# A change to a kernel

A Trainium2 kernel in raw Bass. Each change is traced through the code before it is run; then its result is given, and at the end why.

## The inputs

From the reference program:

~~~python
D_MODEL = 1024
BATCH = 1
SEQ = 256
DEPTH = 1
CTX_LEN = 256
GRID_W = 64
GDN_HEADS = 8
GDN_DK = 64
GDN_DV = 64
SSD_HEADS = 8
SSD_HEADDIM = 64
SSD_GROUPS = 2
SSD_STATE = 128
CONV_W = 5
CHUNK = 64
N_EXPERTS = 32
TOP_K = 4
D_EXPERT = 1024
SWIGLU_LIMIT = 7.0
SWIGLU_ALPHA = 1.702
MOE_BLOCK = 256
EPS = 1e-6
GDN_QK = GDN_HEADS * GDN_DK
GDN_V = GDN_HEADS * GDN_DV
GDN_CONV_CH = 2 * GDN_QK + GDN_V
GDN_COLS = GDN_CONV_CH + GDN_V + 4 * GDN_HEADS
SSD_INNER = SSD_HEADS * SSD_HEADDIM
SSD_BC = SSD_GROUPS * SSD_STATE
SSD_CONV_CH = SSD_INNER + 2 * SSD_BC
SSD_COLS = SSD_CONV_CH + SSD_INNER + 2 * SSD_HEADS
IN_COLS = GDN_COLS + SSD_COLS
D_MIX = GDN_V + SSD_INNER
kernel_name = "hybrid_gdn_ssd_moe_diffusion_layer"
~~~

The reference program's inputs, by name, type and shape:

~~~text
x: float32 [1, 256, 1024]
c: float32 [1, 1024]
ctx: float32 [1, 256, 1024]
c_ctx: float32 [1024]
w_ada: float32 [1, 1024, 6144]
b_ada: float32 [1, 6144]
norm_pre_mix: float32 [1, 1024]
norm_post_mix: float32 [1, 1024]
norm_pre_ffn: float32 [1, 1024]
norm_post_ffn: float32 [1, 1024]
w_in: float32 [1, 1024, 3632]
gdn_conv_w: float32 [1, 5, 1536]
gdn_A_log: float32 [1, 2, 8]
gdn_dt_bias: float32 [1, 2, 8]
gdn_norm_w: float32 [1, 64]
ssd_conv_w: float32 [1, 5, 1024]
ssd_conv_b: float32 [1, 1024]
ssd_A_log: float32 [1, 2, 8]
ssd_dt_bias: float32 [1, 2, 8]
ssd_D: float32 [1, 8]
ssd_norm_w: float32 [1, 512]
w_out: float32 [1, 1024, 1024]
w_router: float32 [1, 1024, 32]
b_router: float32 [1, 32]
w_gate: float32 [1, 32, 1024, 1024]
b_gate: float32 [1, 32, 1024]
w_up: float32 [1, 32, 1024, 1024]
b_up: float32 [1, 32, 1024]
w_down: float32 [1, 32, 1024, 1024]
b_down: float32 [1, 32, 1024]
~~~

## The kernel

This version passes the check below. Parts that the changes do not touch are left out, as marked.

~~~python
from contextlib import ExitStack
import concourse.bass as bass
from concourse import mybir
F32 = mybir.dt.float32
BF16 = mybir.dt.bfloat16
I32 = mybir.dt.int32
ALU = mybir.AluOpType
ACT = mybir.ActivationFunctionType
AX = mybir.AxisListType
P = 128
D = 1024
KT = D // P
CTX = SEQ = 256
ROWS, GRID_W = 4, 64
H = 8
C = 64
NT = 4
# ... lines 18 to 28 left out
FM = ([("k", i, True) for i in range(4)] + [("q", i, False) for i in range(4)]
# ... lines 30 to 32 left out
NKQ = 8
TURNED = []
for _i in range(NKQ, NFM):
    if FM[_i][0] in ("v", "xs", "b"):
# ... lines 37 to 43 stand in the diff
    for name, n in (("ident", 128), ("pick", 2), ("eps", 1), ("lnq", 1), ("zero", 1),
                    ("tri", 256), ("neg", 256), ("same", 128), ("row", 256),
# ... lines 46 to 65 left out
    def mark(self, *step):
        self.n += 1
        if step:
            key = (self.name,) + step
            assert self.book.new.get(key, (self.sem_name,))[0] == self.sem_name, step
            self.book.new[key] = (self.sem_name, self.n)
        return self.sem, 1
    def own(self):
        return self.sem, self.n if self.turn is None else self.turn * self.per + self.n
    def at(self, who, *step, back=0):
        name, value = self.book.old.get((who,) + step) or self.book.new.get((who,) + step) or (f"{who}_dry", 1)
        assert self.book.dry or (who,) + step in self.book.old, (who, step)
        if name in self.book.per_old:
            value = (self.turn - back) * self.book.per_old[name] + value
        return self.sems(name), value
# ... lines 81 to 87 left out
def view(ap, *dims):
    names = "abcdef"[:len(dims)]
    if len(dims) == 1:
        return ap
    return ap.rearrange(f"p ({' '.join(names)}) -> p {' '.join(names)}",
                        **{n: d for n, d in zip(names[:-1], dims[:-1])})
def lay_out_sbuf():
    at = {}
    def put(base, *items):
        for name, n in items:
            assert name not in at
            at[name] = (base, n)
            base += n
        assert base <= ARENA, (base, items)
        return base
    keep = put(0, ("const", NCONST), ("x", 2 * D), ("rows", 4 * D), ("cols", 8 + 20 * 5 + 8),
# ... lines 104 to 115 stand in the diff
    put(CONSTS["qmask"][0] + 256 * LEVELS.index(32), ("negc", 128), ("negs", 128))
    put(at["x"][0], ("tmp", 1024), ("Ysym", 512), ("Z8", 256), ("Y8", 256))
# ... lines 118 to 128 left out
def layer_program(nc, book, x, ctx, consts, cc, b_ada, w_ada, wfm, wz, wsm, cols, small, wrow, w_out, w_router,
                  w_gate, w_up, w_down, b_gate, b_up, b_down, out):
    stack = ExitStack()
    with stack:
        arena = stack.enter_context(nc.sbuf_tensor("arena", [P, ARENA], F32))
        intab = stack.enter_context(nc.sbuf_tensor("intab", [1, 96], I32))
        ps = [stack.enter_context(nc.psum_tensor(f"bank{i}", [P, 512], F32))[:, :] for i in range(8)]
# ... lines 136 to 140 left out
        def area(name, lo=0, n=None):
            base, size = AT[name]
            n = size - lo if n is None else n
            assert lo + n <= size, name
            return arena[:, base + lo:base + lo + n]
        def const(name, lo=0, n=None):
            base, size = CONSTS[name]
            return area("const", base + lo, size - lo if n is None else n)
# ... lines 149 to 151 left out
        negc, negs = view(area("negc"), 2, C), view(area("negs"), 2, C)
        eye64, eye32, group = area("eye64"), area("eye32"), area("group")
        qmask = view(const("qmask"), 5, 2, 128)
        xin = view(area("x"), 2, D)
        rows = view(area("rows"), 4, D)
# ... lines 157 to 163 left out
        kT = view(area("kT"), 4, 512)
        qT = view(area("qT"), 4, 256)
# ... lines 166 to 171 left out
        xmT = view(area("xmT"), KT, 768)
        modp, modq = area("modp"), area("modq")
        ada = view(area("ada"), 2, KT, 512)
        win = view(area("win"), 3, KT, 128)
        xh = area("xh")
        def xh_of(t):
            return xh2 if t % 2 else xh
        pad = view(area("pad"), 2, 2, 260)
# ... lines 180 to 186 stand in the diff
        xt_bank = {2: (4, 5), 3: (6, 7), 0: (5, 7), 1: (0, 1)}
        z_bank = ((0, 1), (4, 6))
# ... lines 189 to 200 left out
        modc = gates(16, 2)
# ... lines 202 to 204 left out
        sm = gates(4, 48)
# ... lines 206 to 209 left out
        gA = gates(4, 32)
        Gc, gl, eG, ekd, egl = (gates(4, 32) for _ in range(5))
        wss = gates(4, 16)
        eglb = gates(2, 4, 32)
# ... lines 214 to 216 left out
        Gs = gates(4, 16)
# ... lines 218 to 220 left out
        DT = view(area("DT"), 4, H, C)
        MT = view(area("MT"), 2, 32, C)
        X0, XT0, Q = (view(area(n), 2, 16, 32) for n in ("X0", "XT0", "Q"))
        XTf = view(area("XTf"), 32, C)
        Xn, Tn = (view(area(n), 16, 32) for n in ("Xn", "Tn"))
        keG = view(area("keG"), 4, H, C)
        WT = [view(area("WT", 1024 * t, 1024) if t < 2 else area("kT", 1024 * (t - 2), 1024), 4, 2, 128) for t in range(NT)]
        attnT = view(area("attnT"), 2, 2, H, C)
        Z8, Y8 = (view(area(n), 4, 8, 8) for n in ("Z8", "Y8"))
        Z21, T1 = (view(area(n), 2, 8, 8) for n in ("Z21", "T1"))
        Ysym = view(area("Ysym"), 2, 16, 16)
        mX, mQ = (view(area(n), 2, 32) for n in ("mX", "mQ"))
        kdS, US = view(area("kdS"), 8, 512), view(area("US"), 8, 512)
# ... lines 234 to 244 stand in the diff
        mix = view(area("mix"), 2, D)
        yt = view(area("yt"), 4, 512)
# ... lines 247 to 313 left out
        def _(sp):
# ... lines 315 to 323 left out
            def load_ada(use):
                load(ada_sem[use] if use < 4 else f"ada{use % 2}", ada_of(use), w_ada_v[:, :, use * 512:use * 512 + 512])
# ... lines 326 to 347 left out
            def load_brow(which):
                load(f"brow{which}", brow[which], b_ada[:, D * (which + 2):D * (which + 3)].broadcast_to([P, D]))
# ... lines 350 to 365 stand in the diff
            barrier(sp, L, "proj")
            sp.wait_ge(*L.at("dve", "XT0", 1))
# ... lines 368 to 410 left out
        def _(pe):
# ... lines 412 to 534 left out
            def norms():
# ... lines 536 to 544 stand in the diff
                n = TURNED.index(i)
                pe.wait_ge(*(L.at("pool", "kT", i) if kind == "k" else L.at("act", "silu", i)))
                if n >= 2:
                    pe.wait_ge(*L.at("act", "turned", TURNED[n - 2]))
                src = kT[:, j] if kind == "k" else bT[:, j] if kind == "b" else conv[:, i % 2]
# ... lines 550 to 555 stand in the diff
                if i == 1:
# ... lines 557 to 566 left out
                if 4 < use <= 12:
                    pe.wait_ge(*L.at("act", "mod", use - 1))
                    if use > 5:
                        pe.wait_ge(*L.at("dve", "row", use - 2))
# ... lines 571 to 578 stand in the diff
            def unit(b, u):
# ... lines 580 to 608 stand in the diff
                    pe.wait_ge(*L.at("pool", "eye32"))
                    for d in range(2):
                        mm(ps[2 + d], ident, eye32.unsqueeze(1).broadcast_to([P, 16, 32]), start=True, stop=False)
                else:
                    pe.wait_ge(*L.at("pool", "unit", 7))
                    pe.wait_ge(*L.at("act", "XTd", 0))
                pe.wait_ge(*L.at("dve", "X0", b))
                for d in range(2):
                    for u in range(16):
                        for i in range(4):
                            r = quarter(i)
                            last = mm(ps[p_bank[b] + d][r, 32 * u:32 * u + 32], MT[r, b, 16 * d + u, 32 * (i % 2):32 * (i % 2) + 32],
                                      X0[r, d, u, :], start=b == 1, stop=b == 1 or u == 15)
                last.then_inc(*L.mark("P", b))
            def level_x(b):
                pe.wait_ge(*L.at("dve", "XT0", b))
                pe.wait_ge(*L.at("dve", "Q", b))
                for u in range(16):
                    for d in range(2):
                        for hh in range(2):
# ... lines 629 to 634 stand in the diff
                            r = quarter(i)
                            last = mm(ps[6 + d][r, 32 * u:32 * u + 32], Q[r, d, u, :], XT0[r, d, u, :], start=True, stop=True)
                last.then_inc(*L.mark("QX", b))
# ... lines 638 to 660 left out
            def solved(b):
# ... lines 662 to 667 stand in the diff
                        pe.wait_ge(*L.at("act", "WT", t - 1))
                    for d in range(2):
                        for hp in range(4):
                            for par in range(2):
                                for half in range(2):
                                    r = slice(64 * half, 64 * half + 64)
                                    last = mm(ps[half][64 * par:64 * par + 64, 256 * d + 64 * hp:256 * d + 64 * hp + 64],
# ... lines 675 to 682 stand in the diff
                        for head in range(H):
# ... lines 684 to 711 left out
            def ssd_input(n, d):
# ... lines 713 to 717 left out
                for g in range(2):
# ... lines 719 to 738 stand in the diff
            level_p(1)
# ... lines 740 to 998 left out
        def _(act):
# ... lines 1000 to 1054 left out
            f(beta, sm[:, :, 0:16], ACT.Exp, scale=-1.0).then_inc(*L.mark("eb"))
            act.wait_ge(*L.at("dve", "absy"))
            f(tsp[:, 0], tsp[:, 0], ACT.Exp, scale=-1.0).then_inc(*L.mark("u"))
# ... lines 1058 to 1063 stand in the diff
                act.wait_ge(*L.at("dve", "conv", i))
                dst = {"k": kT, "q": qT, "b": bT, "c": cT}[kind][:, j] if kind in "kqbc" else conv[:, i % 2, 0:w]
                f(dst, conv[:, i % 2, 0:w], ACT.Silu).then_inc(*L.mark("silu", i))
# ... lines 1067 to 1072 left out
            for i in range(NFM + 1):
                if i < NFM:
# ... lines 1075 to 1078 left out
                    f(pad[:, i % 2, 0:w, 2:258], view(ps[i % 2][:, 0:256 * w], w, 256) if both
                      else ps[i % 2][:, 0:256].rearrange("p (a b) -> p a b", a=1), ACT.Copy).then_inc(*L.mark("pad", i))
                    if i <= NKQ + 1:
                        silu_of(i)
# ... lines 1083 to 1089 stand in the diff
                        f(norm_of(m), norm_of(m), ACT.Exp, scale=-0.5,
                          bias=const("lnq") if FM[m][0] == "q" else const("zero")).then_inc(*L.mark("rn", m))
# ... lines 1092 to 1100 left out
                if ADA_AT <= i < ADA_AT + 8:
                    use = i - ADA_AT + 4
                    act.wait_ge(*L.at("pe", "ada", use))
                    if use > 4:
                        act.wait_ge(*L.at("pe", "row", use - 1))
# ... lines 1106 to 1120 stand in the diff
                act.wait_ge(*L.at("pe", "QX", b))
                act.wait_ge(*L.at("pool", "XTf"))
                for d in range(1 if b else 2):
                    for i in range(4):
                        r = quarter(i)
                        f(XTf[r, 16 * d:16 * d + 16, 32 * (i % 2):32 * (i % 2) + 32], view(ps[6 + d][r, :], 16, 32), ACT.Copy).then_inc(*L.mark("XTd", b))
                act.wait_ge(*L.at("pe", "T", b))
                f(Tn, view(ps[4 + b][:, :], 16, 32), ACT.Copy, scale=-1.0).then_inc(*L.mark("Tn", b))
                act.wait_ge(*L.at("pe", "XTo", b))
                for hh, d in ((0, 0), (0, 1), (1, 0), (1, 1)) if b == 0 else ((0, 0), (0, 1)):
                    r = quarter(2 * hh + d)
                    f(XTf[r, 16 * d:16 * d + 16, 32 - 32 * d:64 - 32 * d], view(ps[4 + b][r, :], 16, 32), ACT.Copy).then_inc(*L.mark("XTo", b))
# ... lines 1133 to 1153 left out
            def ssd_weigh(t, d):
                act.wait_ge(*L.at("pool", "wss"))
                act.wait_ge(*L.at("pe", "W", 3))
                for head in range(H):
# ... lines 1158 to 1164 stand in the diff
            inverses(1)
            ssd_decay(0)
# ... lines 1167 to 1288 left out
        def _(dve):
# ... lines 1290 to 1329 left out
            v.tensor_tensor(newt[:, 1, :], area("sc", 0, 16), newt[:, 0, :], ALU.mult).then_inc(*L.mark())
# ... lines 1331 to 1352 left out
                    v.tensor_scalar(xh_of(n), (xin if first else ctx_in)[:, n], tmp[:, 2 + n:3 + n], None, ALU.mult).then_inc(*L.mark("xh", first + n))
# ... lines 1354 to 1367 left out
                v.tensor_tensor(dst, src, bias_, ALU.add).then_inc(*L.mark("modc", half))
# ... lines 1369 to 1414 left out
                v.tensor_tensor(gA[:, t], sp_[:, t], nega, ALU.mult).then_inc(*L.mark("gA"))
# ... lines 1416 to 1434 left out
            def row_out(use):
# ... lines 1436 to 1441 left out
                v.tensor_tensor(b_, ps[7][:, :], b_, ALU.add).then_inc(*L.mark("row", use))
                if which != 1:
                    row = (0, 3, 1, 2)[which]
# ... lines 1445 to 1450 stand in the diff
                if ADA_AT < i <= ADA_AT + 8:
                    row_out(i - ADA_AT + 3)
                if i == 1:
# ... lines 1454 to 1460 left out
                    v.tensor_tensor(ekd, gl, Gc, ALU.subtract).then_inc(*L.mark("gl-G"))
                    dve.wait_ge(*L.at("act", "lnb"))
                    v.tensor_tensor(Gs, Gc[:, :, 0:16], lnb, ALU.add).then_inc(*L.mark("Gs"))
# ... lines 1464 to 1587 stand in the diff
            def ssd_rel(G):
# ... lines 1589 to 1636 left out
                        v.tensor_copy(nxt[:, 256 * d:256 * d + 256], ps[4 + d][:, 0:256]).then_inc(*L.mark("S", 1))
# ... lines 1638 to 1641 left out
                        v.tensor_tensor(nxt[:, c_], Se[:, n % 2, c_], ps[4 + d][:, 0:256], ALU.add).then_inc(*L.mark("S", n + 1))
# ... lines 1643 to 1650 left out
            O = view(area("O"), 2, 512)
# ... lines 1652 to 1907 left out
        def _(pool):
# ... lines 1909 to 1925 left out
                g_.tensor_copy(eye64[r], ident[r, 64 * half:64 * half + 64]).then_inc(*L.mark("eye64"))
# ... lines 1927 to 1949 left out
                g_.tensor_tensor(mX[:, d], mX[:, d], own[:, 2], ALU.subtract).then_inc(*L.mark("masks"))
# ... lines 1951 to 1956 left out
            for i in range(NKQ):
                kind, j, both = FM[i]
                dst = {"k": kT, "q": qT}[kind][:, j]
# ... lines 1960 to 1965 stand in the diff
            pool.wait_ge(*L.at("dve", "eglb"))
            for par in range(2):
                r = slice(64 * par, 64 * par + 64)
                for c_ in range(8):
# ... lines 1970 to 1990 stand in the diff
            L.stage("delta")
            def keg(G):
                t, d = divmod(G, 2)
                if G >= 4:
                    pool.wait_ge(*L.at("pe", "W", G // 2 - 2))
                pool.wait_ge(*L.own())
                g_.tensor_tensor(keG[:, G % 4], view(k_tm[:, t], H, C),
                                 eG[:, t, 8 * d:8 * d + 8].unsqueeze(2).broadcast_to([P, H, C]), ALU.mult).then_inc(*L.mark("keG", G))
            def unit_diagonal(G):
# ... lines 2000 to 2002 left out
                for half in range(2):
                    pool.wait_ge(*L.own())
                    g_.affine_select(out=u, in_=u, compare_op=ALU.not_equal, fill=1.0, base=-64 * half,
                                     pattern=[[0, H], [-1, C]], channel_multiplier=1).then_inc(*L.mark("unit", G))
            def last_decays(t):
                for d in range(2):
# ... lines 2009 to 2027 stand in the diff
                last_decays(t)
# ... lines 2029 to 2105 left out
    wsm = k_tiles(np.concatenate([w_in[:, 2048:2080], w_in[:, 2080 + 1536:2080 + 1552]], axis=1))
# ... lines 2107 to 2132 left out
    same = (p // C == q // C)
# ... lines 2134 to 2136 left out
    reach = [same & (p <= q), same & (p >= q)]
# ... lines 2138 to 2140 left out
    def level(n, d, c, s):
        if d:
            c, s = s, c
        block = (c // (2 * n) == s // (2 * n)) & (c % (2 * n) >= n) & (s % (2 * n) < n)
        return (c == s) * 1.0 - block
# ... lines 2146 to 2160 left out
~~~

## The check

Each version is built for the chip and then run in the instruction-level simulator with its race detector on. The run must end, and the outputs must be finite and agree with the reference within bounds. A version can fail by a data race, a semaphore race, a deadlock, NaN or inf, wrong values, a read of memory that it has not written, or a refusal by the build. The simulator fills memory that was never written with NaN and refuses most reads of bytes that still belong to an earlier tile.

## Change 1, to the kernel above

~~~diff
--- before.py
+++ after.py
@@ -37,7 +37,8 @@
         TURNED.append(_i)
     if NKQ + 2 <= _i < NKQ + 6:
         TURNED.append(_i - NKQ - 2)
-ADA_AT = 11
+ADA_AT = 3
+SOLVE_AT = 12
 CONSTS = {}
 def _const_layout():
     at = 0
@@ -104,12 +105,15 @@
                ("small", 720), ("gates", 2304))
     ops = put(keep, ("kT", 4 * 512), ("qT", 4 * 256), ("bT", 2 * 512), ("cT", 2 * 256), ("k_tm", 4 * 512),
               ("v_tm", 4 * 512), ("xs_tm", 4 * 512), ("b_tm", 4 * 256), ("z", 4 * 512))
-    put(ops, ("xmT", KT * 768), ("modp", 4 * 512), ("modq", 512), ("ada", 2 * 4096), ("win", 3 * 1024),
-        ("xh", D), ("pad", 2 * 520), ("conv", 2 * 512), ("nrm", 6 * 512), ("sc", 256), ("wsm", 384))
-    g = put(ops, ("MT", 2 * 2048), ("attnT", 2048))
+    g = put(ops, ("ada", 2 * 4096), ("modp", 4 * 512), ("modq", 512), ("nrm", 6 * 512), ("wsm", 384))
+    late = ops + 14336
+    assert g <= late
+    put(late, ("xmT", KT * 768), ("win", 3 * 1024), ("pad", 2 * 520), ("conv", 2 * 512), ("xh", D), ("sc", 256))
+    g = put(ops, ("MT", 2 * 2048), ("attnT", 2048), ("DT", 4 * 512))
     assert g == at["modp"][0]
-    g = put(g, ("DT", 4 * 512), ("X0", 1024), ("XT0", 1024), ("Q", 1024), ("XTf", 2048),
-            ("Xn", 512), ("Tn", 512), ("kdS", 4096), ("US", 4096), ("WT", 2048), ("keG", 4 * 512))
+    g = put(g, ("X0", 1024), ("XT0", 1024), ("Q", 1024), ("XTf", 2048), ("Xn", 512), ("Tn", 512))
+    assert g == late
+    put(g, ("kdS", 4096), ("US", 4096), ("WT", 2048), ("keG", 4 * 512))
     free = CONSTS["qmask"][0]
     free = put(free, ("Z21", 128), ("T1", 128), ("own", 96), ("mX", 64), ("mQ", 64), ("tric", 128), ("eye64", 64), ("eye32", 32), ("group", 4))
     assert free <= CONSTS["qmask"][0] + 256 * LEVELS.index(16)
@@ -180,7 +184,7 @@
         conv = view(area("conv"), 2, 512)
         nrm = area("nrm")
         xh2 = area("nrm", D, D)
-        brow = [xin[:, 0], rows[:, 3], xin[:, 1], area("nrm", 0, D)]
+        brow = [xin[:, 0], rows[:, 3], xin[:, 1], area("modp", 0, D)]
         ada_early = [arena[:, AT["kT"][0]:AT["kT"][0] + 4096], arena[:, AT["v_tm"][0]:AT["v_tm"][0] + 4096]]
         ada_bank = (0, 3, 1, 2)
         ada_sem = ("ada0", "ada2", "ada1", "ada3")
@@ -234,11 +238,12 @@
         S, Sx, Se = view(area("MT", 0, 2048), 4, 512), area("XT0", 0, 512), view(area("X0"), 2, 512)
         sM = DT
         tric = view(area("tric"), 2, C)
-        steps = view(area("ada", 0, 4096), 8, H, C)
-        g_bank = (0, 1, 4, 5, 0, 1, 4, 5)
+        steps = ([view(area("attnT", 512 * G, 512), H, C) for G in range(4)] + [view(area("Q", 512 * G, 512), H, C) for G in range(2)]
+                 + [view(area(n), H, C) for n in ("Xn", "Tn")])
+        g_bank = (6, 7, 6, 7, 0, 1, 4, 5)
         gram_bank = (2, 2, 6, 0)
         p_bank = (2, 6)
-        DTs = [DT[:, G] for G in range(4)] + [view(area("kdS", 512 * G, 512), H, C) for G in range(4)]
+        DTs = [DT[:, G] for G in range(4)] + [view(area("XTf", 512 * G, 512), H, C) for G in range(4)]
         xw = [view(area("MT", 2048, 2048), 2, 2, H, C), view(area("keG"), 2, 2, H, C)]
         SS = [view(area(n, lo, 1024), 2, 512) for n, lo in (("XTf", 0), ("XTf", 1024), ("k_tm", 0), ("k_tm", 1024))]
         SSt = view(area("Q"), 2, 512)
@@ -350,16 +355,18 @@
             sp.wait_ge(*L.at("dve", "xh", 3))
             for which in range(3):
                 load_brow(which)
+            sp.wait_ge(*L.at("pe", "modc", 3))
+            load_brow(3)
+            for use in (4, 5):
+                sp.wait_ge(*L.at("pe", "z", use - 4))
+                load_ada(use)
             for i in range(3, NFM):
                 sp.wait_ge(*L.at("pe", "fm", i - 3))
                 load(f"win{i % 3}", area("win", (i % 3) * 1024, 1024), wfm[i])
-                use = i - ADA_AT + 5
-                if 4 <= use < 12:
-                    sp.wait_ge(*(L.at("pe", "z", use - 4) if use < 6 else L.at("pe", "slot", use - 2)))
+                use = i - ADA_AT + 3
+                if 6 <= use < 12:
+                    sp.wait_ge(*L.at("pe", "slot", use - 2))
                     load_ada(use)
-                if i == NKQ + 6:
-                    sp.wait_ge(*L.at("pool", "kT", NKQ - 1))
-                    load_brow(3)
             L.stage("proj")
             sp.wait_ge(*L.own())
             sp.nop().then_inc(*L.mark("end", "proj"))
@@ -536,9 +543,9 @@
                 for i in range(NKQ):
                     w = 512 if FM[i][2] else 256
                     pe.wait_ge(*L.at("pool", "sq", i))
-                    if i >= 4:
-                        pe.wait_ge(*L.at("act", "ln", i - 4))
-                    bk = ps[(2, 7, 3, 6)[i % 4]]
+                    if i >= 2:
+                        pe.wait_ge(*L.at("act", "ln", i - 2))
+                    bk = ps[(2, 6)[i % 2]]
                     mm(bk[:, 0:w], const("same"), norm_of(i), start=True, stop=True).then_inc(*L.mark("ssq", i))
             def turn(i):
                 kind, j, both = FM[i]
@@ -550,6 +557,32 @@
                 for t in range(NT):
                     last = nc.tensor.transpose(ps[4 + n % 2][:, 128 * t:128 * t + 128], src[:, 128 * t:128 * t + 128], ident)
                 last.then_inc(*L.mark("turn", i))
+            def spread_decays(G):
+                pe.wait_ge(*L.at("pool", "steps", G))
+                if G == 0:
+                    pe.wait_ge(*L.at("dve", "eglb"))
+                    pe.wait_ge(*L.at("dve", "row", 11))
+                if G in (2, 3):
+                    pe.wait_ge(*L.at("dve", "rel", G - 2))
+                mm(ps[g_bank[G]], const("same"), steps[G].rearrange("p h c -> p (h c)"), start=True, stop=True).then_inc(*L.mark("Gb", G))
+            def gram(t):
+                if t == 3:
+                    pe.wait_ge(*L.at("dve", "rel", 5))
+                first = gram_bank[t]
+                for hp in range(4):
+                    for half in range(2):
+                        tokens = slice(128 * t + 64 * half, 128 * t + 64 * half + 64)
+                        r = slice(64 * half, 64 * half + 64)
+                        for par in range(2):
+                            k_ = kT[64 * par:64 * par + 64, hp, tokens]
+                            at_ = 64 * hp + (256 if t == 1 else 0)
+                            last = mm(ps[first + par][r, at_:at_ + 64], k_, k_, start=True, stop=True)
+                        if t >= 2:
+                            for par in range(2):
+                                k_ = kT[64 * par:64 * par + 64, hp, tokens]
+                                q_ = qT[64 * par:64 * par + 64, hp, 128 * (t - 2) + 64 * half:128 * (t - 2) + 64 * half + 64]
+                                last = mm(ps[first + par][r, 256 + 64 * hp:320 + 64 * hp], k_, q_, start=True, stop=True)
+                last.then_inc(*L.mark("gram", t))
             for i in range(NFM + 1):
                 if i < NFM:
                     fm(i)
@@ -571,8 +604,17 @@
                     mm(ps[7], const("rowb"), modq, start=True, stop=True).then_inc(*L.mark("row", use - 1))
                 if 4 <= use < 12:
                     if use == 4:
-                        pe.wait_ge(*L.at("act", "ln", NKQ - 1))
+                        pe.wait_ge(*L.at("act", "sm"))
                     ada_chunk(use, 3)
+                if i == SOLVE_AT:
+                    spread_decays(0)
+                    spread_decays(1)
+                if i == SOLVE_AT + 1:
+                    spread_decays(2)
+                    spread_decays(3)
+                    pe.wait_ge(*L.at("pool", "kT", 3))
+                    gram(0)
+                    gram(1)
             pe.wait_ge(*L.own())
             pe.nop().then_inc(*L.mark("end", "proj"))
             L.stage("delta")
@@ -580,29 +622,6 @@
                 return b[:, 128 * u:128 * u + 128]
             def quarter(i):
                 return slice(32 * i, 32 * i + 32)
-            def spread_decays(G):
-                pe.wait_ge(*L.at("pool", "steps", G))
-                if G >= 4:
-                    pe.wait_ge(*L.at("dve", "rel", G - 4))
-                mm(ps[g_bank[G]], const("same"), steps[:, G].rearrange("p h c -> p (h c)"), start=True, stop=True).then_inc(*L.mark("Gb", G))
-            def gram(t):
-                if t == 3:
-                    pe.wait_ge(*L.at("dve", "rel", 5))
-                first = gram_bank[t]
-                for hp in range(4):
-                    for half in range(2):
-                        tokens = slice(128 * t + 64 * half, 128 * t + 64 * half + 64)
-                        r = slice(64 * half, 64 * half + 64)
-                        for par in range(2):
-                            k_ = kT[64 * par:64 * par + 64, hp, tokens]
-                            at_ = 64 * hp + (256 if t == 1 else 0)
-                            last = mm(ps[first + par][r, at_:at_ + 64], k_, k_, start=True, stop=True)
-                        if t >= 2:
-                            for par in range(2):
-                                k_ = kT[64 * par:64 * par + 64, hp, tokens]
-                                q_ = qT[64 * par:64 * par + 64, hp, 128 * (t - 2) + 64 * half:128 * (t - 2) + 64 * half + 64]
-                                last = mm(ps[first + par][r, 256 + 64 * hp:320 + 64 * hp], k_, q_, start=True, stop=True)
-                last.then_inc(*L.mark("gram", t))
             def level_p(b):
                 if b == 0:
                     pe.wait_ge(*L.at("dve", "MT", 3))
@@ -629,6 +648,8 @@
                             r = quarter(2 * hh + d)
                             last = mm(ps[4 + b][r, 32 * u:32 * u + 32], XT0[r, d, u, :], Q[r, d, u, :], start=True, stop=True)
                 last.then_inc(*L.mark("XQ", b))
+                if b == 0:
+                    pe.wait_ge(*L.at("dve", "MT", 5))
                 for d in range(2):
                     for u in range(16):
                         for i in range(4):
@@ -662,6 +683,8 @@
                 pe.wait_ge(*L.at("act", "XTo", b))
                 if b:
                     pe.wait_ge(*L.at("dve", "XTo", 1))
+                else:
+                    pe.wait_ge(*L.at("dve", "MT", 7))
                 for t in range(2 * b, 2 * b + 2):
                     pe.wait_ge(*L.at("pool", "keG", 2 * t + 1))
                     if t:
@@ -675,8 +698,6 @@
                                               keG[r, 2 * (t % 2) + d, 2 * hp + par, :], XTf[r, 16 * d + 8 * (t % 2) + 2 * hp + par, :],
                                               start=True, stop=True)
                     last.then_inc(*L.mark("W", t))
-                    if t == 0:
-                        pe.wait_ge(*L.at("dve", "MT", 7))
                     for d in range(2):
                         if t:
                             pe.wait_ge(*L.at("act" if t <= 2 else "dve", "U", 2 * t - 2 + d))
@@ -719,20 +740,16 @@
                     last = mm(ps[2 + d][:, 256 * g:256 * g + 256], b_tm[r, t, 128 * g:128 * g + 128],
                               xw[t // 2][r, t % 2, d, 4 * g:4 * g + 4, :], start=True, stop=True)
                 last.then_inc(*L.mark("BX", n, d))
+            level_p(0)
             pe.wait_ge(*L.at("act", "pad", NFM - 1))
             pe.wait_ge(*L.at("act", "turned", TURNED[-1]))
-            for G in range(4):
+            for G in range(4, 8):
                 spread_decays(G)
             pe.wait_ge(*L.at("pool", "kT", NKQ - 1))
-            pe.wait_ge(*L.at("act", "mod", 11))
-            gram(0)
-            gram(1)
-            pe.wait_ge(*L.at("dve", "row", 11))
+            pe.wait_ge(*L.at("dve", "rel", 3))
             gram(2)
-            for G in range(4, 8):
-                spread_decays(G)
             gram(3)
-            level_p(0)
+            pe.wait_ge(*L.at("dve", "rel", 7))
             level_x(0)
             last_product(0)
             last_level(0)
@@ -1058,6 +1075,9 @@
             act.wait_ge(*L.at("dve", "1+u"))
             f(tsp[:, 2], tsp[:, 1], ACT.Ln).then_inc(*L.mark("lnw"))
             f(lnb, eb1, ACT.Ln).then_inc(*L.mark("lnb"))
+            def decays(G):
+                act.wait_ge(*L.at("dve", "rel", G))
+                f(DTs[G], DTs[G], ACT.Exp).then_inc(*L.mark("DT", G))
             def silu_of(i):
                 kind, j, both = FM[i]
                 w = 512 if both else 256
@@ -1083,7 +1103,7 @@
                 if i == NKQ + 1:
                     for m in range(NKQ):
                         act.wait_ge(*L.at("pe", "ssq", m))
-                        bk = ps[(2, 7, 3, 6)[m % 4]]
+                        bk = ps[(2, 6)[m % 2]]
                         f(norm_of(m), bk[:, 0:512 if FM[m][2] else 256], ACT.Ln, bias=const("eps")).then_inc(*L.mark("ln", m))
                     act.wait_ge(*L.own())
                     for m in range(NKQ):
@@ -1106,15 +1126,15 @@
                     f(modq, ps[3][:, :], ACT.Copy).then_inc(*L.mark("mod", use))
                 if NKQ + 1 < i < NFM:
                     silu_of(i)
+                if i == SOLVE_AT + 1:
+                    for G in range(4):
+                        decays(G)
             act.wait_ge(*L.own())
             act.nop().then_inc(*L.mark("end", "proj"))
             barrier(act, L, "proj")
             L.stage("delta")
             def quarter(i):
                 return slice(32 * i, 32 * i + 32)
-            def decays(G):
-                act.wait_ge(*L.at("dve", "rel", G))
-                f(DTs[G], DTs[G], ACT.Exp).then_inc(*L.mark("DT", G))
             def inverses(b):
                 act.wait_ge(*L.at("pe", "XQ", b))
                 f(Xn, view(ps[4 + b][:, :], 16, 32), ACT.Copy).then_inc(*L.mark("Xn", b))
@@ -1158,7 +1178,7 @@
                     f(xw[1][:, t - 2, d, head, :], xs_tm[:, t, 64 * head:64 * head + 64], ACT.Copy,
                       scale=wss[:, t, 8 * d + head:8 * d + head + 1]).then_inc(*L.mark("xw", t, d))
             f(ssq[:, 0:1], const("eps"), ACT.Exp).then_inc(*L.mark())
-            for G in range(8):
+            for G in range(4, 8):
                 decays(G)
             inverses(0)
             solutions(0)
@@ -1445,6 +1465,104 @@
                     dve.wait_ge(*L.own())
                     v.scalar_tensor_tensor(out=rows[:, row, r], in0=b_, scalar=1.0 if which == 2 else 0.0, in1=rows[:, row, r],
                                                  op0=ALU.add, op1=ALU.mult).then_inc(*L.mark("scaled", use))
+            def decay(G):
+                dve.wait_ge(*L.at("pe", "Gb", G))
+                dve.wait_ge(*L.at("pool", "NG", G))
+                v.tensor_tensor(DTs[G], view(ps[g_bank[G]][:, :], H, C), DTs[G], ALU.add).then_inc(*L.mark("rel", G))
+            def couple(G):
+                t, d = divmod(G, 2)
+                b, t_in = divmod(t, 2)
+                dve.wait_ge(*L.at("pe", "gram", max(t, 1)))
+                dve.wait_ge(*L.at("act", "DT", G))
+                for par in range(2):
+                    bk, DT_ = ps[gram_bank[t] + par], DTs[G][:, par:8:2]
+                    if t >= 2:
+                        v.tensor_tensor(attnT[:, t - 2, d, par:8:2], view(bk[:, 256:512], 4, C), DT_, ALU.mult).then_inc(*L.mark())
+                    u = 16 * d + 8 * t_in
+                    src = bk[:, 256:512] if t == 1 else bk[:, 0:256]
+                    v.tensor_tensor(MT[:, b, u + par:u + 8:2], view(src, 4, C), DT_, ALU.mult).then_inc(*L.mark("MT", G))
+            def pack_blocks(b):
+                dve.wait_ge(*L.own())
+                packed = view(area("tmp", 512, 512), 32, 16)
+                for g in range(4):
+                    src, of = MT[:, b, :, 16 * g:16 * g + 16], group[:, g:g + 1]
+                    if g == 0:
+                        v.tensor_scalar(packed, src, of, None, ALU.mult).then_inc(*L.mark())
+                    else:
+                        dve.wait_ge(*L.own())
+                        v.scalar_tensor_tensor(out=packed, in0=src, scalar=of, in1=packed, op0=ALU.mult, op1=ALU.add).then_inc(*L.mark("packed", b))
+                dve.wait_ge(*L.own())
+                v.transpose(view(area("tmp", 0, 512), 16, 32), packed.rearrange("p u c -> p c u")).then_inc(*L.mark())
+            def solve_rows(b):
+                dve.wait_ge(*L.own())
+                both = view(area("tmp", 0, 512), 16, 2, 16).rearrange("p c j r -> p j c r")
+                for j in range(2):
+                    blk = both[:, j]
+                    for q in range(2):
+                        e_ = slice(8 * q, 8 * q + 8)
+                        v.scalar_tensor_tensor(out=Z8[:, 2 * j + q], in0=blk[:, e_, e_], scalar=-1.0,
+                                               in1=blk[:, e_, e_].rearrange("p c r -> p r c"),
+                                               op0=ALU.mult, op1=ALU.subtract).then_inc(*L.mark())
+                    v.scalar_tensor_tensor(out=Z21[:, j], in0=blk[:, 8:16, 0:8], scalar=-1.0,
+                                           in1=blk[:, 0:8, 8:16].rearrange("p c r -> p r c"),
+                                           op0=ALU.mult, op1=ALU.subtract).then_inc(*L.mark())
+                dve.wait_ge(*L.own())
+                dve.wait_ge(*L.at("pool", "Y8"))
+                v.tensor_copy(Y8[:, :, 1, 0:1], Z8[:, :, 1, 0:1]).then_inc(*L.mark())
+                for i in range(2, 8):
+                    t_ = view(area("tmp", 0, 4 * i * i), 4, i, i)
+                    dve.wait_ge(*L.own())
+                    v.tensor_tensor(t_, Y8[:, :, 0:i, 0:i].rearrange("p b j k -> p b k j"),
+                                    Z8[:, :, i, 0:i].unsqueeze(2).broadcast_to([P, 4, i, i]), ALU.mult).then_inc(*L.mark())
+                    dve.wait_ge(*L.own())
+                    v.tensor_reduce(Y8[:, :, i, 0:i], t_, AX.X, ALU.add).then_inc(*L.mark())
+            def solve_corner(b):
+                t_ = view(area("tmp"), 2, 8, 8, 8)
+                dve.wait_ge(*L.own())
+                for j in range(2):
+                    v.tensor_tensor(t_[:, j], Y8[:, 2 * j].rearrange("p j k -> p k j").unsqueeze(2).broadcast_to([P, 8, 8, 8]),
+                                    Z21[:, j].unsqueeze(1).broadcast_to([P, 8, 8, 8]), ALU.mult).then_inc(*L.mark())
+                dve.wait_ge(*L.own())
+                v.tensor_reduce(T1.rearrange("p a b c -> p (a b c)"), view(area("tmp"), 128, 8), AX.X, ALU.add).then_inc(*L.mark())
+                dve.wait_ge(*L.own())
+                for j in range(2):
+                    v.tensor_tensor(t_[:, j], Y8[:, 2 * j + 1].unsqueeze(2).broadcast_to([P, 8, 8, 8]),
+                                    T1[:, j].unsqueeze(1).broadcast_to([P, 8, 8, 8]), ALU.mult).then_inc(*L.mark())
+            def solve_whole(b):
+                t_ = view(area("tmp"), 2, 8, 8, 8)
+                dve.wait_ge(*L.own())
+                for j in range(2):
+                    for q in range(2):
+                        e_ = slice(8 * q, 8 * q + 8)
+                        v.tensor_tensor(Ysym[:, j, e_, e_], Y8[:, 2 * j + q], Y8[:, 2 * j + q].rearrange("p j k -> p k j"), ALU.add).then_inc(*L.mark())
+                    v.tensor_reduce(Ysym[:, j, 8:16, 0:8], t_[:, j], AX.X, ALU.add).then_inc(*L.mark())
+                dve.wait_ge(*L.own())
+                for j in range(2):
+                    v.tensor_copy(Ysym[:, j, 0:8, 8:16], Ysym[:, j, 8:16, 0:8].rearrange("p r k -> p k r")).then_inc(*L.mark("Ysym", b))
+            def spread_inverses(b):
+                src = view(area("tmp", 0, 512), 32, 16)
+                dve.wait_ge(*L.own())
+                v.transpose(src.rearrange("p u c -> p c u"), area("Ysym").rearrange("p (u c) -> p c u", c=16)).then_inc(*L.mark("turned", b))
+                dve.wait_ge(*L.at("pool", "masks"))
+                if b:
+                    dve.wait_ge(*L.at("pe", "QX", b - 1))
+                dve.wait_ge(*L.own())
+                for dst, step in ((X0, "X0"), (XT0, "XT0")):
+                    for d in range(2):
+                        m_ = mX[:, d if step == "X0" else 1 - d]
+                        v.tensor_tensor(dst[:, d].rearrange("p u (b c) -> p u b c", b=2),
+                                        src[:, 16 * d:16 * d + 16, :].unsqueeze(2).broadcast_to([P, 16, 2, 16]),
+                                        m_.rearrange("p (b c) -> p b c", b=2).unsqueeze(1).broadcast_to([P, 16, 2, 16]),
+                                        ALU.mult).then_inc(*L.mark(step, b))
+            def level(b):
+                dve.wait_ge(*L.at("pe", "P", b))
+                for d in range(2):
+                    v.tensor_tensor(Q[:, d], view(ps[p_bank[b] + d][:, :], 16, 32), mQ[:, d].unsqueeze(1).broadcast_to([P, 16, 32]), ALU.mult).then_inc(*L.mark("Q", b))
+            def inverses(b):
+                dve.wait_ge(*L.at("pe", "QX", b))
+                for i in range(4):
+                    r = quarter(i)
+                    v.tensor_copy(XTf[r, 16:32, 32 * (i % 2):32 * (i % 2) + 32], view(ps[7][r, :], 16, 32)).then_inc(*L.mark("XTd", b))
             for i in range(NFM + 1):
                 if i < NFM:
                     conv_of(i)
@@ -1464,124 +1582,42 @@
                 if i == NKQ + 3:
                     dve.wait_ge(*L.at("pe", "eglb"))
                     v.tensor_copy(eglb.rearrange("p a b c -> p (a b c)"), ps[6][:, 256:512]).then_inc(*L.mark("eglb"))
+                    dve.wait_ge(*L.at("pool", "eye64"))
+                    v.tensor_reduce(group, eye64.rearrange("p (g c) -> p g c", g=4), AX.X, ALU.add).then_inc(*L.mark())
+                if i == SOLVE_AT:
+                    decay(0)
+                    decay(1)
+                if i == SOLVE_AT + 1:
+                    decay(2)
+                    decay(3)
+                if i == SOLVE_AT + 2:
+                    for G in range(4):
+                        couple(G)
+                if i == SOLVE_AT + 3:
+                    pack_blocks(0)
+                if i == SOLVE_AT + 4:
+                    solve_rows(0)
+                if i == SOLVE_AT + 5:
+                    solve_corner(0)
+                if i == SOLVE_AT + 6:
+                    solve_whole(0)
+                if i == SOLVE_AT + 7:
+                    spread_inverses(0)
             dve.wait_ge(*L.own())
             dve.nop().then_inc(*L.mark("end", "proj"))
             barrier(dve, L, "proj")
             L.stage("delta")
             def quarter(i):
                 return slice(32 * i, 32 * i + 32)
-            def decay(G):
-                dve.wait_ge(*L.at("pe", "Gb", G))
-                dve.wait_ge(*L.at("pool", "NG", G))
-                v.tensor_tensor(DTs[G], view(ps[g_bank[G]][:, :], H, C), DTs[G], ALU.add).then_inc(*L.mark("rel", G))
-            def couple(G):
-                t, d = divmod(G, 2)
-                b, t_in = divmod(t, 2)
-                dve.wait_ge(*L.at("pe", "gram", max(t, 1)))
-                dve.wait_ge(*L.at("act", "DT", G))
-                for par in range(2):
-                    bk, DT_ = ps[gram_bank[t] + par], DTs[G][:, par:8:2]
-                    if t >= 2:
-                        v.tensor_tensor(attnT[:, t - 2, d, par:8:2], view(bk[:, 256:512], 4, C), DT_, ALU.mult).then_inc(*L.mark())
-                    u = 16 * d + 8 * t_in
-                    src = bk[:, 256:512] if t == 1 else bk[:, 0:256]
-                    v.tensor_tensor(MT[:, b, u + par:u + 8:2], view(src, 4, C), DT_, ALU.mult).then_inc(*L.mark("MT", G))
-            def pack_blocks(b):
-                dve.wait_ge(*L.own())
-                packed = view(area("tmp", 512, 512), 32, 16)
-                for g in range(4):
-                    src, of = MT[:, b, :, 16 * g:16 * g + 16], group[:, g:g + 1]
-                    if g == 0:
-                        v.tensor_scalar(packed, src, of, None, ALU.mult).then_inc(*L.mark())
-                    else:
-                        dve.wait_ge(*L.own())
-                        v.scalar_tensor_tensor(out=packed, in0=src, scalar=of, in1=packed, op0=ALU.mult, op1=ALU.add).then_inc(*L.mark("packed", b))
-                dve.wait_ge(*L.own())
-                v.transpose(view(area("tmp", 0, 512), 16, 32), packed.rearrange("p u c -> p c u")).then_inc(*L.mark())
-            def substitute(b):
-                pack_blocks(b)
-                dve.wait_ge(*L.own())
-                both = view(area("tmp", 0, 512), 16, 2, 16).rearrange("p c j r -> p j c r")
-                for j in range(2):
-                    blk = both[:, j]
-                    for q in range(2):
-                        e_ = slice(8 * q, 8 * q + 8)
-                        v.scalar_tensor_tensor(out=Z8[:, 2 * j + q], in0=blk[:, e_, e_], scalar=-1.0,
-                                               in1=blk[:, e_, e_].rearrange("p c r -> p r c"),
-                                               op0=ALU.mult, op1=ALU.subtract).then_inc(*L.mark())
-                    v.scalar_tensor_tensor(out=Z21[:, j], in0=blk[:, 8:16, 0:8], scalar=-1.0,
-                                           in1=blk[:, 0:8, 8:16].rearrange("p c r -> p r c"),
-                                           op0=ALU.mult, op1=ALU.subtract).then_inc(*L.mark())
-                dve.wait_ge(*L.own())
-                dve.wait_ge(*L.at("pool", "Y8"))
-                v.tensor_copy(Y8[:, :, 1, 0:1], Z8[:, :, 1, 0:1]).then_inc(*L.mark())
-                for i in range(2, 8):
-                    t_ = view(area("tmp", 0, 4 * i * i), 4, i, i)
-                    dve.wait_ge(*L.own())
-                    v.tensor_tensor(t_, Y8[:, :, 0:i, 0:i].rearrange("p b j k -> p b k j"),
-                                    Z8[:, :, i, 0:i].unsqueeze(2).broadcast_to([P, 4, i, i]), ALU.mult).then_inc(*L.mark())
-                    dve.wait_ge(*L.own())
-                    v.tensor_reduce(Y8[:, :, i, 0:i], t_, AX.X, ALU.add).then_inc(*L.mark())
-                t_ = view(area("tmp"), 2, 8, 8, 8)
-                dve.wait_ge(*L.own())
-                for j in range(2):
-                    v.tensor_tensor(t_[:, j], Y8[:, 2 * j].rearrange("p j k -> p k j").unsqueeze(2).broadcast_to([P, 8, 8, 8]),
-                                    Z21[:, j].unsqueeze(1).broadcast_to([P, 8, 8, 8]), ALU.mult).then_inc(*L.mark())
-                dve.wait_ge(*L.own())
-                v.tensor_reduce(T1.rearrange("p a b c -> p (a b c)"), view(area("tmp"), 128, 8), AX.X, ALU.add).then_inc(*L.mark())
-                dve.wait_ge(*L.own())
-                for j in range(2):
-                    v.tensor_tensor(t_[:, j], Y8[:, 2 * j + 1].unsqueeze(2).broadcast_to([P, 8, 8, 8]),
-                                    T1[:, j].unsqueeze(1).broadcast_to([P, 8, 8, 8]), ALU.mult).then_inc(*L.mark())
-                dve.wait_ge(*L.own())
-                for j in range(2):
-                    for q in range(2):
-                        e_ = slice(8 * q, 8 * q + 8)
-                        v.tensor_tensor(Ysym[:, j, e_, e_], Y8[:, 2 * j + q], Y8[:, 2 * j + q].rearrange("p j k -> p k j"), ALU.add).then_inc(*L.mark())
-                    v.tensor_reduce(Ysym[:, j, 8:16, 0:8], t_[:, j], AX.X, ALU.add).then_inc(*L.mark())
-                dve.wait_ge(*L.own())
-                for j in range(2):
-                    v.tensor_copy(Ysym[:, j, 0:8, 8:16], Ysym[:, j, 8:16, 0:8].rearrange("p r k -> p k r")).then_inc(*L.mark("Ysym", b))
-            def spread_inverses(b):
-                src = view(area("tmp", 0, 512), 32, 16)
-                dve.wait_ge(*L.own())
-                v.transpose(src.rearrange("p u c -> p c u"), area("Ysym").rearrange("p (u c) -> p c u", c=16)).then_inc(*L.mark("turned", b))
-                dve.wait_ge(*L.at("pool", "masks"))
-                if b:
-                    dve.wait_ge(*L.at("pe", "QX", b - 1))
-                dve.wait_ge(*L.own())
-                for dst, step in ((X0, "X0"), (XT0, "XT0")):
-                    for d in range(2):
-                        m_ = mX[:, d if step == "X0" else 1 - d]
-                        v.tensor_tensor(dst[:, d].rearrange("p u (b c) -> p u b c", b=2),
-                                        src[:, 16 * d:16 * d + 16, :].unsqueeze(2).broadcast_to([P, 16, 2, 16]),
-                                        m_.rearrange("p (b c) -> p b c", b=2).unsqueeze(1).broadcast_to([P, 16, 2, 16]),
-                                        ALU.mult).then_inc(*L.mark(step, b))
-            def level(b):
-                dve.wait_ge(*L.at("pe", "P", b))
-                for d in range(2):
-                    v.tensor_tensor(Q[:, d], view(ps[p_bank[b] + d][:, :], 16, 32), mQ[:, d].unsqueeze(1).broadcast_to([P, 16, 32]), ALU.mult).then_inc(*L.mark("Q", b))
-            def inverses(b):
-                dve.wait_ge(*L.at("pe", "QX", b))
-                for i in range(4):
-                    r = quarter(i)
-                    v.tensor_copy(XTf[r, 16:32, 32 * (i % 2):32 * (i % 2) + 32], view(ps[7][r, :], 16, 32)).then_inc(*L.mark("XTd", b))
-            dve.wait_ge(*L.at("pool", "eye64"))
-            v.tensor_reduce(group, eye64.rearrange("p (g c) -> p g c", g=4), AX.X, ALU.add).then_inc(*L.mark())
-            for G in range(4):
+            level(0)
+            for G in range(4, 8):
                 decay(G)
-            for G in range(4):
-                couple(G)
-            decay(4)
-            decay(5)
-            substitute(0)
-            spread_inverses(0)
-            decay(6)
-            decay(7)
             for G in range(4, 8):
                 couple(G)
-            level(0)
-            substitute(1)
+            pack_blocks(1)
+            solve_rows(1)
+            solve_corner(1)
+            solve_whole(1)
             spread_inverses(1)
             level(1)
             inverses(1)
@@ -1960,6 +1996,27 @@
                 pool.wait_ge(*L.at("act", "rn", i))
                 pool.wait_ge(*L.own())
                 g_.tensor_tensor(dst, dst, norm_of(i), ALU.mult).then_inc(*L.mark("kT", i))
+            def start_decay(G):
+                t, d = divmod(G, 2)
+                reach = negc if t >= 2 else negs
+                pool.wait_ge(*L.own())
+                g_.tensor_tensor(DTs[G], reach[:, d].unsqueeze(1).broadcast_to([P, H, C]),
+                                 Gs[:, t, 8 * d:8 * d + 8].unsqueeze(2).broadcast_to([P, H, C]), ALU.subtract).then_inc(*L.mark("NG", G))
+            def steps_of(G):
+                t, d = divmod(G, 2)
+                pool.wait_ge(*L.own())
+                g_.tensor_tensor(steps[G], tric[:, d].unsqueeze(1).broadcast_to([P, H, C]),
+                                 gA[:, t, 8 * d:8 * d + 8].unsqueeze(2).broadcast_to([P, H, C]), ALU.mult).then_inc(*L.mark("steps", G))
+            pool.wait_ge(*L.at("dve", "Gs"))
+            pool.wait_ge(*L.at("pe", "ada", 11))
+            for G in range(4):
+                steps_of(G)
+                start_decay(G)
+            pool.wait_ge(*L.at("dve", "row", 11))
+            pool.wait_ge(*L.own())
+            g_.memset(area("Y8"), 0.0).then_inc(*L.mark())
+            pool.wait_ge(*L.own())
+            g_.memset(view(area("Y8"), 4, 64)[:, :, 0:64:9], 1.0).then_inc(*L.mark("Y8"))
             pool.wait_ge(*L.at("act", "ekd"))
             pool.wait_ge(*L.own())
             g_.tensor_tensor(ekdb, ekd[:, :, 0:16], beta, ALU.mult).then_inc(*L.mark())
@@ -1970,21 +2027,10 @@
                     for d in range(2):
                         pool.wait_ge(*L.own())
                         g_.tensor_copy(eglS[r, step_of(c_, d), d], eglb[r, c_ % 2, c_ // 2, 8 * d + par:8 * d + 8:2]).then_inc(*L.mark("eglS"))
-            def start_decay(G):
-                t, d = divmod(G, 2)
-                reach = negc if t >= 2 else negs
-                pool.wait_ge(*L.own())
-                g_.tensor_tensor(DTs[G], reach[:, d].unsqueeze(1).broadcast_to([P, H, C]),
-                                 Gs[:, t, 8 * d:8 * d + 8].unsqueeze(2).broadcast_to([P, H, C]), ALU.subtract).then_inc(*L.mark("NG", G))
-            pool.wait_ge(*L.at("dve", "Gs"))
-            for G in range(4):
+            pool.wait_ge(*L.at("pe", "row", 11))
+            for G in range(4, 8):
+                steps_of(G)
                 start_decay(G)
-            pool.wait_ge(*L.at("pe", "ada", 10))
-            for G in range(8):
-                t, d = divmod(G, 2)
-                pool.wait_ge(*L.own())
-                g_.tensor_tensor(steps[:, G], tric[:, d].unsqueeze(1).broadcast_to([P, H, C]),
-                                 gA[:, t, 8 * d:8 * d + 8].unsqueeze(2).broadcast_to([P, H, C]), ALU.mult).then_inc(*L.mark("steps", G))
             pool.wait_ge(*L.own())
             pool.nop().then_inc(*L.mark("end", "proj"))
             barrier(pool, L, "proj")
@@ -2009,19 +2055,11 @@
                     pool.wait_ge(*L.own())
                     g_.tensor_tensor(view(kdS[:, 2 * t + d], H, C), view(k_tm[:, t], H, C),
                                      ekdb[:, t, 8 * d:8 * d + 8].unsqueeze(2).broadcast_to([P, H, C]), ALU.mult).then_inc(*L.mark("kdS", t))
-            for G in range(4, 8):
-                start_decay(G)
-            pool.wait_ge(*L.own())
-            g_.memset(area("Y8"), 0.0).then_inc(*L.mark())
-            pool.wait_ge(*L.own())
-            g_.memset(view(area("Y8"), 4, 64)[:, :, 0:64:9], 1.0).then_inc(*L.mark("Y8"))
-            pool.wait_ge(*L.at("pe", "Gb", 7))
+            for G in range(4):
+                keg(G)
+            pool.wait_ge(*L.at("dve", "MT", 7))
             pool.wait_ge(*L.own())
             g_.memset(area("XTf"), 0.0).then_inc(*L.mark("XTf"))
-            pool.wait_ge(*L.at("dve", "XT0", 0))
-            for G in range(4):
-                keg(G)
-            pool.wait_ge(*L.at("dve", "XT0", 1))
             for G in range(4, 8):
                 unit_diagonal(G)
             for t in range(NT):
~~~

### Trace

1. Hunks in order.
 - `ADA_AT` goes from 11 to 3, and `SOLVE_AT = 12` is new.
 - Layout: `ada`, `modp`, `modq`, `nrm`, `wsm` now sit at `ops`; `xmT`, `win`, `pad`, `conv`, `xh`, `sc` at `late`. `DT` joins `MT` and `attnT`; `X0` to `Tn` end at `late`.
 - `brow[3]` moves from `nrm` to `modp`.
 - `steps` is spread over `attnT`, `Q`, `Xn`, `Tn`. `g_bank` becomes (6,7,6,7,0,1,4,5). `DTs[4..7]` move to `XTf`.
 - SP: earlier loads of `brow3` and ada 4 and 5; new index for ada 6 to 11.
 - PE: norms use banks 2 and 6. `spread_decays(0..3)` and `gram(0..1)` move into proj. `level_p(0)` moves to the head of delta. New waits on `MT` 5, `MT` 7, `rel` 3, `rel` 7.
 - ACT: `decays(0..3)` in proj.
 - DVE: helpers hoisted, batch 0 solved in proj, `level(0)` first in delta.
 - Pool: steps, decays and `Y8` in proj; `XTf` memset and `keg` regated.

2. Layout in words relative to `ops`. `ada` 0–8192, `modp` –10240, `modq` –10752, `nrm` –13824, `wsm` –14208, below 14336. `xmT` 14336–20480, `win` –23552, `pad` –24592, `conv` –25616, `xh` –26640, `sc` –26896. Delta side: `MT` 0–4096, `attnT` –6144, `DT` –8192 (equals `modp`), `X0` –9216, `XT0` –10240, `Q` –11264, `XTf` –13312, `Xn` –13824, `Tn` –14336 (equals `late`). Both asserts hold. Old proj parts summed to 26768; growth is 128 words.

3. SP order: can the ada loads deadlock? `use = i`. At i=6, after `fm` 3, SP waits for `slot` 4, which belongs to PE trip 3, and that trip needs only `win` 3 and ada 4, both issued. At i=11 SP waits for `slot` 9, of PE trip 8, while PE needs ada 11 at trip 10. No cycle in the printed lines. The place of `z` on PE is left out.

4. Do PE norms still clash with ada work? Ada chunks take bank 3 and row products bank 7 from trip 3 on. Norms use (2,6) and wait for `ln` i-2, so each bank is read before reuse. The first chunk waits for `("act","sm")`, whose mark is left out. At use 12 (i=11) PE waits for `mod` 11, so bank 3 is free for `gram(0)`. Bank 2 was last read by `ln` 6. `gram(0)` waits for `kT` 3, which follows `rn` 3, which follows ACT's own wait after all `ln`. Closed.

5. Is bank 6 free for `Gb` 0? `spread_decays(0)` waits for `eglb` and `row` 11, covering banks 6 and 7. `Gb` 2 and 3 wait for `rel` 0 and 1. DVE trip 12 runs `decay(0)` and `decay(1)`; PE trip 13 follows; DVE trip 13 then takes 2 and 3; ACT trip 13 waits for `rel` 3; DVE trip 14 waits for `DT`. ACT issues `pad` 13 before its decays, so `conv_of(13)` can run. No cycle.

6. Proj writes over live proj buffers? `steps[0..3]` (4096–6144) and `DT` (6144–8192) lie in ada slot 1. Pool waits for `("pe","ada",11)`, the last reader. `MT` batch 0 lies in slot 0, last read by chunk 10, and `couple` waits for `gram` 1, later on PE. `X0` and `XT0` lie in `modp`, holding `brow[3]`; DVE itself consumes that through trip 11 and writes `X0` at trip 19 after an own wait. `Y8` lies in `brow[2]`; Pool waits for `row` 11, whose count also covers `scaled` 9. Closed.

7. Second Pool group. `steps[4]` is `Q` 0–512, which is `modq`; Pool waits for `("pe","row",11)`, its last reader. `steps[5]` is `Q` 512–1024, which is the first 512 of `nrm`; Pool itself finished the `kT` loop. `steps[6]` is the tail of `nrm`, and `steps[7]` lies over `wsm`. `DTs[4..7]` in `XTf` lie over `nrm` 512–2560. These writes are gated. The data then waits in `Q` until PE reads it in delta.

8. Who reads `steps[4]` and `steps[5]`, and who next writes `Q`? PE in delta runs `level_p(0)`, then the `pad` and `turned` waits, then `for G in range(4, 8): spread_decays(G)`. The read is `mm(ps[g_bank[G]], const("same"), steps[G]...)`, marked `Gb` 4 and 5.
 DVE in delta runs `level(0)` first. It does `dve.wait_ge(*L.at("pe", "P", 0))` and then, for d = 0 and 1, writes `Q[:, d]` from `ps[2 + d]`. `Q[:, 0]` is exactly `steps[4]`, and `Q[:, 1]` exactly `steps[5]`.

9. Is there an order between those accesses? `P` 0 is incremented by the last matmul of `level_p(0)`, ahead of `spread_decays(4)` on PE. Reaching it says nothing of the later `Gb` 4 matmul. The first DVE wait on `Gb` 4 is in `decay(4)`, after `level(0)`. In the other direction, `spread_decays(4)` waits only for `("pool","steps",4)`; `G == 0` and `G in (2, 3)` do not apply. The proj barrier precedes the DVE write, and on PE only its own `end` mark precedes the read. PE waits for `Q` 0 only in `level_x(0)`, after the reads. So the DVE write and PE read of the same `Q` bytes are unordered. The Trainium skill's architecture overview says the engines run in parallel and are synchronised only by semaphores, so no queue order helps. With an unlucky schedule `Gb` 4 or 5 sums products of `Q` in place of steps.

10. Remaining delta places. `level_p(0)` uses banks 2 and 3 after `MT` 3. `gram(2)` into 6 and 7 waits for `rel` 3; `gram(3)` into 0 and 1 waits for `rel` 5. `QX` 0 into 6 and 7 waits for `MT` 5, `solved(0)` into 0 and 1 for `MT` 7, and `XQ` into 4 follows `rel` 7. The `XTf` memset waits for `MT` 7, after every read of `DTs[4..7]`. Those close.

11. Weighing. Bank moves and proj reuse carry their waits. The access left open is DVE's `Q` write in `level(0)` against PE's `steps[4]` and `steps[5]` reads. The missing order is present on every schedule, so a race detector should meet it whatever the timing; wrong values would be only a possible consequence. Forecast: a data race on the `Q` area at the start of delta.

Verdict before the run: it fails with a data race (chance of passing: 4 in 100).

### Result

The version failed with a data race.

~~~text
RaceCondition: Single-core race (core 0)
WRITE(arena) without proper synchronization with prior op READ(arena) which is PE instruction #635, but this WRITE is only synchronized with PE instructions through #634.
Prior Instruction I-1029 :  PE Matmult wait:S[pool_proj]>=94 out=[dt.float32@bank0_set:[[512, 128], [1, 512]]] in=[dt.float32@arena_set+36233:[[53100, 128], [1, 512]], dt.float32@arena_set+645:[[53100, 128], [1, 128]]] start_tensor_calc=True stop_tensor_calc=True tile_size=(128, 128) tile_position=(0, 0)  update:S[pe_delta]++1
Current Instruction I-4826 : DVE TensorTensor wait:S[pe_delta]>=1 out=[dt.float32@arena_set+36233:[[53100, 128], [1, 512]]] in=[dt.float32@bank2_set:[[512, 128], [1, 512]], dt.float32@arena_set+1445:[[53100, 128], [0, 16], [1, 32]]] op=AluOpType.mult  update:S[dve_delta]++1
~~~

## Trying a fix

Steps 8 and 9 found it: PE #635, reading arena_set+36233 into bank0, is `Gb` 4; DVE I-4826 is `level(0)` writing `Q[:, 0]` after only pe_delta>=1, `P` 0. A DVE wait for `Gb` 5 covers both halves. `unit_diagonal` likely needs `packed` 1.

~~~diff
--- before.py
+++ after.py
@@ -1610,4 +1610,5 @@
             def quarter(i):
                 return slice(32 * i, 32 * i + 32)
+            dve.wait_ge(*L.at("pe", "Gb", 5))
             level(0)
             for G in range(4, 8):
@@ -2061,4 +2062,5 @@
             pool.wait_ge(*L.own())
             g_.memset(area("XTf"), 0.0).then_inc(*L.mark("XTf"))
+            pool.wait_ge(*L.at("dve", "packed", 1))
             for G in range(4, 8):
                 unit_diagonal(G)
~~~

PE reaches `Gb` 5 without any DVE step of delta, so the new wait cannot deadlock and orders both reads before both `Q` writes. The removed `XT0` 1 wait had also kept `unit_diagonal` behind `pack_blocks(1)`; waiting for `packed` 1 restores that order, is harmless if a left-out line already waits, and needs nothing from later Pool work. A second hidden race in delta remains the main risk. Chance of passing: 83 in 100.

The patched version passed the check.

The run confirms that the patched version passes; it was not run on a chip. The `Gb` 5 wait cures the fault and keeps the moved stages, but it also holds the `Q[:, 0]` write, which needs only `Gb` 4, until `Gb` 5. The `packed` 1 wait guessed at the left-out lines of `unit_diagonal`; no run tested either wait alone, so that one is not proven to be needed. The printed code shows no further place to mend.

## Why change 1 failed

A wait covers only what precedes the increment it counts; the code and the message give this rule. Before the change `steps` already shared words with `Q`: `ada` began at 8704 relative to `ops` and `Q` at 10240, so `steps` 3 and 4 filled `Q`. That was safe because PE issued all of `spread_decays` ahead of `level_p(0)`, and DVE ran every `decay` before `level(0)`. The change puts `steps` 4 and 5 in `Q` and moves both `level_p(0)` and `level(0)` ahead of the work on them, so neither order holds any longer. The skill's architecture overview calls unsynchronised concurrent access a real hazard, so a chip has no protection here either; wrong numbers there are possible, not run.

The trace in hindsight. The forecast was right, by the reported cause. Steps 8 and 9 decided it and hold. Step 2's sums recount correctly (proj 26768 before, 26896 after), as do the overlaps in step 7.

Step 1 lists the PE wait for `MT` 7 as new; it stood in `solved(0)` after the `W` 0 products, and the change moves it ahead of them.

Step 3 rested on the unprinted `z` and `slot` marks, step 4 on the unprinted `sm` mark. Step 6's claim about `scaled` 9 rests on the partly unprinted `row_out`. Step 7 says "These writes are gated" without naming the readers of `wsm` under `steps[7]`, which are left out. Step 10 does not weigh the removed `XT0` 1 wait, which had kept `unit_diagonal` behind `pack_blocks(1)`; whether left-out lines keep that order is not shown.

The patched version's pass settles, for the simulator, the doubts about the layout and the reused banks. It does not settle the `unit_diagonal` question for the failing version, because it adds the `packed` 1 wait.

To carry over. When a later step overwrites staged operands, check that some wait, direct or through a chain of other waits, puts the overwrite after their last read, especially where a change moves the producer of the awaited increment ahead of the reads.
